# A change to a kernel

A Trainium2 kernel in Tile. Each change is traced through the code before it is run; then its result is given, and at the end why.

## The inputs

From the reference program:

~~~python
D_MODEL = 1024
BATCH = 1
SEQ = 512
DEPTH = 1
HEAD_DIM = 128
DN_HEADS = D_MODEL // 256
DN_WIDTH = DN_HEADS * HEAD_DIM
CONV_WIDTH = 4
CHUNK = 64
SWA_GROUPS = ((128, 1), (512, 4), (2048, 16))
N_GROUPS = 3
SWA_HEADS = D_MODEL // 256
SWA_WIDTH = SWA_HEADS * HEAD_DIM
ROPE_DIM = HEAD_DIM // 4
ROPE_THETA = 500000.0
N_BRANCHES = 2
EPS = 1e-6
NEG_INF = -1e30
IN_SIZES = (3 * DN_WIDTH, DN_WIDTH, DN_HEADS, DN_HEADS,
            N_GROUPS * SWA_WIDTH, N_GROUPS * SWA_WIDTH, N_GROUPS * SWA_WIDTH, SWA_WIDTH,
            N_BRANCHES * D_MODEL)
IN_COLS = sum(IN_SIZES)
DEPTH_2 = 2
N_MEM = 256
GRID_W = 64
Q_BLOCK = 128
NEG_INF_2 = -1e30
D_FF = 2816
MLA_HEADS = 8
MLA_Q_LORA = 256
MLA_KV_LORA = 128
MLA_NOPE = 64
MLA_ROPE = 32
MLA_QK = MLA_NOPE + MLA_ROPE
MLA_V = 64
ROPE_THETA_2 = 10000.0
SWA_HEADS_2 = 4
SWA_KV_HEADS = 2
SWA_GROUP = SWA_HEADS_2 // SWA_KV_HEADS
SWA_DH = 64
SWA_WINDOW = 128
NA_HEADS = 4
NA_DH = 64
NA_KR = 8
NA_KC = 16
MEM_HEADS = 4
def setup_inputs(seed=0):
    out = dict(first_inputs(seed))
    for name, value in second_inputs(seed + 1).items():
        if name != "x":
            out[name + "_2"] = value
    return out
def setup_inputs(seed=0):
    import zlib
    import numpy as np
    out = dict(_drawn_inputs(seed))
    spreads = {}
    factors = {'norm_w': 3.901,
     'dn_dt_bias': 8.0,
     'dn_norm_w': 5.719,
     'q_norm_w': 8.0,
     'k_norm_w': 8.0,
     'ffn1_norm_2': 4.515,
     'mla_q_norm_2': 6.844,
     'mla_kv_norm_2': 3.129,
     'mla_q_gain_2': 6.515,
     'mla_k_gain_2': 6.236,
     'swa_q_gain_2': 8.0,
     'swa_k_gain_2': 8.0,
     'swa_sink_2': 6.525,
     'na_q_gain_2': 8.0,
     'na_k_gain_2': 8.0,
     'mem_norm_x_2': 8.0,
     'mem_norm_m_2': 8.0,
     'mem_q_gain_2': 8.0,
     'mem_k_gain_2': 8.0,
     'ffn2_norm_2': 7.004}
    for name, (base, spread) in spreads.items():
        noise = np.random.default_rng([zlib.crc32(name.encode()), seed]).standard_normal(out[name].shape)
        drawn = base * np.exp(spread * noise) if base else spread * noise
        out[name] = __import__('jax').numpy.asarray(drawn.astype(out[name].dtype))
    for name, factor in factors.items():
        out[name] = (out[name] * factor).astype(out[name].dtype)
    return out
~~~

## The kernel

This version passes the check below. Parts that the changes do not touch are left out, as marked.

~~~python
from contextlib import ExitStack
import numpy as np
import concourse.bass as bass
import concourse.tile as tile
from concourse import mybir
F32 = mybir.dt.float32
F32R = mybir.dt.float32r
BF16 = mybir.dt.bfloat16
AF = mybir.ActivationFunctionType
OP = mybir.AluOpType
AX = mybir.AxisListType
T = 512
D = 1024
KD = D // 128
L2 = 2
FF = 2816
NFF = FF // 128
HFF = NFF // 2
EPS = 1e-6
NEG = -1e30
CH = 2176
def _cols(v, n):
    return np.ascontiguousarray(v.reshape(n, 128).T)
def _ktile(w):
    k, c = w.shape
    return np.ascontiguousarray(w.reshape(k // 128, 128, c).transpose(1, 0, 2)).reshape(128, -1)
def _chunks(w, width):
    return np.stack([_ktile(w[:, i:i + width]) for i in range(0, w.shape[1], width)])
class Packer:
    def __init__(self):
        self.parts, self.at, self.n = [], {}, 0
    def add(self, name, a):
        a = np.asarray(a, np.float32).reshape(128, -1)
        self.at[name] = (self.n, a.shape[1])
        self.parts.append(a)
        self.n += a.shape[1]
    def array(self):
        return np.ascontiguousarray(np.concatenate(self.parts, axis=1))
def _rows(v):
    v = np.asarray(v, np.float32).reshape(1, -1)
    return np.broadcast_to(v, (128, v.shape[1]))
def _rope_tables(theta):
    inv = np.float32(1) / (np.float32(theta) ** (np.arange(0, 32, 2, dtype=np.float32) / np.float32(32)))
    if theta == 500000.0:
        inv = np.float32(theta) ** (-np.arange(0, 32, 2, dtype=np.float32) / np.float32(32))
    ang = np.arange(T, dtype=np.float32)[:, None] * inv[None, :]
    return np.cos(ang).astype(np.float32), np.sin(ang).astype(np.float32)
def _masks_first():
    l = np.arange(128)[:, None]
# ... lines 50 to 52 left out
    for delta in (3, 2, 1, 0, -1, -2, -3):
# ... lines 54 to 57 left out
        else:
            ok = (df >= 1) & (df <= 32)
        parts.append(ok)
    parts.append(df >= 0)
    parts.append((df >= 0) & (df % 4 == 0))
    return np.where(np.stack(parts, 1), np.float32(0), np.float32(NEG)).reshape(128, -1)
def _masks_inverse():
    a = np.arange(128)
    same = (a[:, None] // 64) == (a[None, :] // 64)
    parts = [np.where(same & (a[:, None] <= a[None, :]), 0.0, NEG)]
    for b in (1, 2, 4, 8, 16, 32):
        m = ((a[:, None] // (2 * b)) == (a[None, :] // (2 * b))) & (a[:, None] // b > a[None, :] // b)
        parts.append(np.where(m, -1.0, 0.0))
        if b == 1:
            parts.append(np.where(m.T, -1.0, 0.0))
    return np.stack(parts, 1).reshape(128, 1024)
MASKS = {"maskT": 0, "M1": 1, "M1T": 2, "M2": 3, "M4": 4, "M8": 5, "M16": 6, "M32": 7}
def _bias_swa():
    q = np.arange(128)[:, None, None]
    h = np.arange(4)[None, :, None]
    k = np.arange(384)[None, None, :] - 128
    dist = np.abs(q - k)
    slope = (2.0 ** (-2.0 * (h + 1))).astype(np.float32)
    return np.where(dist <= 128, -slope * dist.astype(np.float32), np.float32(NEG)).astype(np.float32).reshape(128, -1)
# ... lines 82 to 95 left out
def prep(I):
    I = {k: np.asarray(v) for k, v in I.items()}
    A = {}
# ... lines 99 to 105 left out
    for l in range(L2):
# ... lines 107 to 110 left out
        for n, d in (("mla", 64), ("swa", 64), ("na", 64), ("mem", 64)):
            for s in "qk":
                g = I[f"{n}_{s}_gain_2"][l]
                if n == "mla":
# ... lines 115 to 126 left out
    p.add("alog", _rows(np.tile(I["dn_a_log"][0], 4)))
    p.add("dt", _rows(np.tile(I["dn_dt_bias"][0], 4)))
# ... lines 129 to 135 left out
    A["cb"] = _masks_inverse()
    p.add("mask", _masks_first())
    c, s = _rope_tables(500000.0)
    cc = np.concatenate([c, c], 1).reshape(128, 4, 32)
    ss = np.concatenate([-s, s], 1).reshape(128, 4, 32)
    p.add("cos", cc)
    p.add("sin", ss)
    A["c1"] = p.array()
    P1 = p
    p = Packer()
    p.add("swab", _bias_swa())
    c, s = _rope_tables(10000.0)
    p.add("cos", np.concatenate([c, c], 1).reshape(4, 128, 32).transpose(1, 0, 2))
    p.add("sin", np.concatenate([-s, s], 1).reshape(4, 128, 32).transpose(1, 0, 2))
    A["c2"] = p.array()
    P2 = p
    w = I["w_in"][0]
    ba = np.zeros((D, 128), np.float32)
    ba[:, :8] = w[:, 2048:2056]
    A["w_ba"] = _ktile(ba)
    A["w_qkv"] = _chunks(w[:, :1536], 256)
    A["w_dnz"] = _chunks(w[:, 1536:2048], 256)
    o = 2056
    sw = w[:, o:o + 4608].reshape(D, 3, 3, 4, 128).transpose(0, 3, 1, 2, 4).reshape(D, 4608)
    A["w_swa"] = _chunks(sw, 256)
    o += 4608
    A["w_swz"] = _chunks(w[:, o:o + 512], 256)
    o += 512
    A["w_gate"] = _chunks(w[:, o:o + 2048], 256)
    A["w_bdn"] = _chunks(I["w_branch_dn"][0], 512)
    A["w_bsw"] = _chunks(I["w_branch_swa"][0], 512)
    A["w_out"] = _chunks(I["w_out"][0], 256)
    for l in range(L2):
        for n in ("ffn1", "ffn2"):
            w = I[f"{n}_w_in_2"][l]
            w = np.concatenate([w[:, :FF].reshape(D, NFF, 128), w[:, FF:].reshape(D, NFF, 128)], axis=2).reshape(D, -1)
            A[f"{n}_a{l}"] = _chunks(w, 256)
            w = I[f"{n}_w_out_2"][l]
            A[f"{n}_b{l}"] = np.concatenate([_chunks(w[:FF // 2], 128), _chunks(w[FF // 2:], 128)])
        w = I["w_mix_in_2"][l]
        A[f"mixq{l}"] = _ktile(w[:, :256])
        A[f"mixkv{l}"] = _ktile(w[:, 256:384])
        sq = w[:, 416:672].reshape(D, 4, 64)[:, [0, 2, 1, 3]].reshape(D, 256)
        za = np.concatenate([w[:, 384:416], sq, w[:, 672:928]], axis=1)
        A[f"mixA{l}"] = _chunks(za, 272)
        A[f"mixN{l}"] = _chunks(w[:, 928:], 256)
        w = I["mla_w_uq_2"][l]
        A[f"uq{l}"] = np.stack([_ktile(w[:, :384]), _ktile(w[:, 384:])])
        A[f"ukv{l}"] = I["mla_w_ukv_2"][l].reshape(128, 2, 4, 2, 64).transpose(1, 0, 3, 2, 4).reshape(2, 128, 512)
        w = I["w_mix_out_2"][l]
        A[f"mixo_mla{l}"] = _chunks(w[:512], 256)
        A[f"mixo_swa{l}"] = _chunks(w[512:768], 512)
        A[f"mixo_na{l}"] = _chunks(w[768:], 512)
        A[f"memq{l}"] = _chunks(I["mem_w_q_2"][l], 256)
        A[f"memkv{l}"] = _chunks(I["mem_w_kv_2"][l], 256)
        A[f"memo{l}"] = _ktile(I["mem_w_o_2"][l])
        A[f"nab{l}"] = _bias_na(I["na_rel_bias_2"][l])
    A = {k: np.ascontiguousarray(v, np.float32) for k, v in A.items()}
    return A, (P0.at, P1.at, P2.at)
class Prog:
    def __init__(self, ctx, tc, A, at, O):
        self.tc, self.nc, self.A, self.at, self.O = tc, tc.nc, A, at, O
        P = lambda n, b, **k: ctx.enter_context(tc.tile_pool(name=n, bufs=b, **k))
# ... lines 199 to 207 left out
        PS = bass.MemoryType.PSUM
        self.q_acc = P("acc", 3, space=PS)
        self.q_s = P("ss", 2, space=PS)
        self.q_t = P("st", 3, space=PS)
        self.due, self.clock, self.bg = [], 0, []
        self.room(768, raw=3, k=1, p=3, pt=2)
    def room(self, width, **pools):
        if self.scope:
            self.scope.close()
        self.scope = self.ctx.enter_context(ExitStack())
        self.width = width
        for name, bufs in pools.items():
            setattr(self, f"p_{name}", self.scope.enter_context(self.tc.tile_pool(name=f"{name}{width}", bufs=bufs)))
    def start(self):
        self.cst = self.const("cst", self.at[0])
        self.ident = self.c("ident")
        self.ones = self.c("ones")
        self.half = self.p_c.tile([128, 1], F32, name="half")
        self.nc.vector.memset(self.half, -0.5)
    def later(self, n, fn, *a):
        self.due.append((self.clock + n, len(self.due), fn, a))
    def tick(self, steps=1):
        self.clock += 1
        while True:
            run = [d for d in self.due if d[0] <= self.clock]
            if not run:
                break
            d = min(run, key=lambda d: d[0])
            self.due.remove(d)
            d[2](*d[3])
        for _ in range(steps):
            self.step()
    def step(self):
        while self.bg:
            try:
                next(self.bg[0])
                return True
            except StopIteration:
                self.bg.pop(0)
        return False
    def flush(self):
        while self.due:
            self.tick(0)
        while self.step():
            pass
    def const(self, name, at, pool=None):
        n = self.A[name].shape[1]
        t = (pool or self.p_c).tile([128, n], F32, name=name, tag=name)
        self.nc.sync.dma_start(t, self.A[name])
        return t, at
    def c(self, name, src=None):
        t, at = src or self.cst
        o, n = at[name]
        return t[:, o:o + n]
    def b(self, dt=F32):
        return self.p_b.tile([128, 512], dt, name="b", tag="b")
    def p(self):
        return self.p_p.tile([128, self.width], F32, name="p", tag="p")
    def pt(self, dt=F32):
        return self.p_pt.tile([128, self.width], dt, name="pt", tag="pt")
    def x4(self, dt=F32R):
        return self.p_x.tile([128, 4, 512], dt, name="x", tag="x")
    def h(self, dt=F32):
        return self.p_h.tile([128, 4, 512], dt, name="h", tag="h")
    def acc(self):
        return self.q_acc.tile([128, 512], F32, name="acc", tag="acc")
    def ss(self):
        return self.q_s.tile([128, 512], F32, name="ss", tag="ss")
    def st(self):
        return self.q_t.tile([128, 512], F32, name="st", tag="st")
    def small(self, n=32):
        assert n <= 32
        return self.p_s.tile([128, 32], F32, name="s", tag="s", bufs=17)[:, :n]
    def chunk3(self, ap, k, parts=1, low=None):
        nc = self.nc
        low = low or nc.vector
        c = ap.shape[1] // k
        per = k if k * c <= CH // 2 else -(-k // 2)
        hi, lo = [], []
        for k0 in range(0, k, per):
            m = min(per, k - k0) * c
            h = self.p_w.tile([128, CH // 2], F32R, name="wh", tag="wh")
            l = self.p_w.tile([128, CH // 2], F32R, name="wl", tag="wl")
            r = self.p_raw.tile([128, CH // 2], F32, name="raw", tag="raw")
            nc.sync.dma_start(r[:, :m], ap[:, k0 * c:k0 * c + m])
            for i in range(parts):
                s = slice(i * m // parts, (i + 1) * m // parts)
                nc.scalar.activation(h[:, s], r[:, s], AF.Copy)
                low.tensor_tensor(l[:, s], r[:, s], h[:, s].bitcast(F32), op=OP.subtract)
            hi += [h[:, o:o + c] for o in range(0, m, c)]
            lo += [l[:, o:o + c] for o in range(0, m, c)]
        return hi, lo
    def split(self, src, hi, lo, scale=None):
        nc = self.nc
        if scale is None:
            nc.scalar.activation(hi, src, AF.Copy)
            nc.vector.tensor_tensor(lo, src, hi.bitcast(F32), op=OP.subtract)
        else:
            nc.scalar.activation(hi, src, AF.Copy, scale=scale)
            nc.vector.scalar_tensor_tensor(lo, src, scale, hi.bitcast(F32), op0=OP.mult, op1=OP.subtract)
    def gemm_f(self, ps, wh, wl, c0, c1, x, first=True, last=True):
        mm = self.nc.tensor.matmul
        n = len(x)
        for k, (xh, xl) in enumerate(x):
            a, b = wh[k][:, c0:c1], wl[k][:, c0:c1]
            mm(ps, a, xh, start=first and k == 0, stop=False)
            mm(ps, a, xl, start=False, stop=False)
            mm(ps, b, xh, start=False, stop=last and k == n - 1)
    def gemm_f2(self, pa, pb, wh, wl, c0, x, late=1):
        mm = self.nc.tensor.matmul
        n = len(x)
        for ks in (range(n - late), range(n - late, n)):
            for ps, c in ((pa, c0), (pb, c0 + 128)):
                for k in ks:
                    a, b = wh[k][:, c:c + 128], wl[k][:, c:c + 128]
                    mm(ps, a, x[k][0], start=k == 0, stop=False, skip_group_check=True)
                    mm(ps, a, x[k][1], start=False, stop=False, skip_group_check=True)
                    mm(ps, b, x[k][0], start=False, stop=k == n - 1, skip_group_check=True)
    def gemm_t(self, ps, x, sel, wh, wl, c0, c1, ks=None):
        mm = self.nc.tensor.matmul
        n = len(x)
        part = dict(skip_group_check=True) if ks else {}
        for k in ks or range(n):
            a, b = sel(x[k][0]), sel(x[k][1])
            mm(ps, a, wh[k][:, c0:c1], start=k == 0, stop=False, **part)
            mm(ps, a, wl[k][:, c0:c1], start=False, stop=False, **part)
            mm(ps, b, wh[k][:, c0:c1], start=False, stop=k == n - 1, **part)
    def turn(self, ps, src, n=4):
        for i in range(n):
            self.nc.tensor.transpose(ps[:, i * 128:(i + 1) * 128], src(i), self.ident)
    def rsqrt(self, out, ms, scale, eps=EPS):
        n = ms.shape[1]
        self.nc.vector.tensor_scalar(out, ms, scale, eps, op0=OP.mult, op1=OP.add)
        self.nc.gpsimd.tensor_tensor(out, out, self.half.to_broadcast([128, n]), op=OP.pow)
    def norm_split(self, xt, gain, out=None, n=T, parts_first=False):
        return Norm(self, xt, gain, out, n, parts_first)
    def col_sums(self, acc, sels):
        ps = self.st()
        for i, s in enumerate(sels):
            self.nc.tensor.matmul(ps[:, i:i + 1], s(acc), self.ones[:, 0:1], start=True, stop=True)
        return ps[:, :len(sels)]
    def row_ps(self, cols):
        ps = self.ss()
        for i in range(4):
            self.nc.tensor.matmul(ps[:, i * 128:(i + 1) * 128], cols[:, i:i + 1].to_broadcast([128, 128]),
                                  self.ident, start=True, stop=True)
        return ps
    def row(self, cols, R=None):
        ps = self.row_ps(cols)
        if R is None:
            R = self.p_r.tile([128, 512], F32, name="R", tag="R")
        self.nc.scalar.activation(R, ps, AF.Copy)
        return R
    def piped(self, items, lag=2):
        n = len(items)
        for i in range(n + lag + 1):
            for stage, j in ((1, i - lag), (0, i), (2, i - lag - 1)):
                if 0 <= j < n:
                    items[j][stage]()
            yield
    def pipe(self, items, lag=2, steps=1):
        for _ in self.piped(items, lag):
            self.tick(steps)
class Norm:
    def __init__(self, g, xt, gain, out=None, n=T, parts_first=False):
        self.g, self.acc, self.parts, self.n = g, None, [], n
        for k in range(KD):
# ... lines 375 to 377 left out
            g.split(xt(k), xh, xl, gain[:, k:k + 1])
            self.parts.append((xh, xl))
            if not parts_first:
                self.acc = self.add(self.acc, xt(k), None)
# ... lines 382 to 384 left out
        self._rc = self._R = None
    def add(self, acc, x, scale, engine=None):
        g, nc = self.g, self.g.nc
        sq = g.b()[:, :self.n]
        if scale is None:
            nc.scalar.activation(sq, x, AF.Square)
        else:
            nc.scalar.activation(sq, x, AF.Square, scale=scale)
        if acc is None:
            return sq
        (engine or nc.gpsimd).tensor_tensor(acc, acc, sq, op=OP.add)
        return acc
    def cols(self, extra=()):
        if self._rc is None:
            g = self.g
            sels = [nat(i) for i in range(self.n // 128)] + list(extra)
            self._rc = g.p_s.tile([128, 8], F32, name="rc", tag="rc", bufs=3)[:, :len(sels)]
            g.rsqrt(self._rc, g.col_sums(self.acc, sels), 1.0 / D)
        return self._rc
    def row(self):
        if self._R is None:
            self._R = self.g.row(self.cols())
        return self._R
def nat(i):
    return lambda t: t[:, i * 128:(i + 1) * 128]
def mod4(r):
    return lambda t: t[:, r:T:4]
def by_col(t):
    return t.rearrange("p (r c) -> p c r", r=8)
def bc(col, n):
    return col[:, :, None].to_broadcast([128, col.shape[1], n])
def tview(xt):
    return lambda k: xt[k // 4][:, k % 4]
def hs(h):
    return slice(h * 128, (h + 1) * 128)
def v3(t):
    return t.rearrange("p (h i) -> p h i", h=4)
def first_block(g):
    nc, A = g.nc, g.A
    xt = [g.h(), g.h()]
    X = tview(xt)
# ... lines 426 to 434 left out
    C = lambda n: g.c(n, c1)
    cb = g.p_k.tile([128, 8, 128], BF16, name="cb", tag="cb")
# ... lines 437 to 440 left out
    CB = lambda n: cb[:, MASKS[n]][:, None].to_broadcast([128, 4, 128])
    identb = g.p_k.tile([128, 128], BF16, name="identb", tag="identb")
# ... lines 443 to 445 left out
    col = g.p_s.tile([128, 12, 16], F32, name="col", bufs=1)
# ... lines 447 to 450 left out
    def rates():
        rc = norm.cols([mod4(i) for i in range(4)])
        R = norm.row()
        ba = g.b()
        nc.vector.tensor_tensor(ba[:8], psba[:8], R[:8], op=OP.mult)
        g.later(1, rates2, ba)
    def rates2(ba):
        ps = g.st()
# ... lines 459 to 472 left out
    def decays():
        ps = g.st()
        nc.tensor.matmul(ps[:, 0:16], C("tri"), cv(GG), start=True, stop=True)
        nc.tensor.matmul(ps[:, 16:32], C("suf"), cv(GG), start=True, stop=True)
        nc.scalar.activation(col[:, EGC:EGC + 2].rearrange("p a b -> p (a b)"), ps[:, :32], AF.Exp)
        nc.vector.tensor_tensor(cv(FK), cv(EGC), cv(BETA), op=OP.mult)
# ... lines 479 to 508 left out
    S = {}
    egl = g.p_s.tile([128, 4, 2, 4], F32, name="egl", bufs=1)
# ... lines 511 to 530 left out
    def values():
        S["vb"] = g.h()
        for p in range(4):
            ps = g.st()
            g.turn(ps, lambda h: qkv[2][:, h, hs(p)])
            nc.vector.tensor_tensor(v3(S["vb"][:, p]), v3(ps), bc(cp(BETA, p), 128), op=OP.mult)
            yield
    def decay(p):
        G = g.b()
        nc.gpsimd.tensor_tensor(v3(G), C("tri")[:, None].to_broadcast([128, 4, 128]), bc(cp(GG, p), 128), op=OP.mult)
        return G
    def between(p):
        G = decay(p)
        yield
        ps = g.ss()
        nc.tensor.matmul(ps, C("suf"), G, start=True, stop=False)
        nc.tensor.matmul(v3(ps), identb, CB("maskT"), start=False, stop=True)
        dts[p] = g.b()
        nc.scalar.activation(dts[p], ps, AF.Exp)
    def gram(name, p, rhs):
        if name not in S:
            S[name] = g.h()
        ps = g.ss()
        for h in range(4):
            nc.tensor.matmul(ps[:, hs(h)], qkv[1][:, h, hs(p)], rhs[:, h, hs(p)], start=True, stop=True)
        nc.vector.tensor_tensor(S[name][:, p], ps, dts[p], op=OP.mult)
    def key_grams():
        for p in range(4):
            yield from between(p)
            yield
            gram("N", p, S["kb"])
        S.pop("kb")
    def query_grams():
        S["qe"] = g.h()
        G = decay(0)
        for p in range(4):
# ... lines 567 to 572 left out
            if p < 3:
                G = decay(p + 1)
# ... lines 575 to 591 left out
    rc, R = norm.cols(), norm.row()
# ... lines 593 to 597 left out
    for p in range(4):
        N = N4[:, p]
        Ts[p], Us[p] = T4[:, p], g.b()
        ps = g.st()
# ... lines 602 to 607 left out
    def part(t, b, i):
        return t.rearrange("p (h n two b) -> p h n two b", h=4, two=2, b=b)[:, :, :, i]
    def packed(ps, b):
        return ps[:, :256].rearrange("p (h n b) -> p h n b", h=4, b=b)
    def inv_mm(ps, lhsT, rhs):
        for h in range(4):
            nc.tensor.matmul(ps[:, h], lhsT[:, hs(h)], rhs[:, h], start=True, stop=True)
    def inv_x(p, b):
        ps = packed(g.ss(), b)
        inv_mm(ps, N4[:, p], part(Ts[p], b, 0))
        m = cb[:, MASKS[f"M{b}"]].rearrange("p (n two b) -> p n two b", two=2, b=b)[:, :, 0]
        nc.vector.tensor_tensor(part(Xs[p], b, 0), ps, m[:, None].to_broadcast([128, 4, 64 // b, b]), op=OP.mult)
    def inv_tu(p, b):
        X = Xs.pop(p)
# ... lines 622 to 648 left out
    for _ in inverse():
        g.tick()
    g.flush()
    qkv.clear()
    nw4 = g.h()
    for p in range(4):
        ps = g.ss()
        for h in range(4):
            nc.tensor.matmul(ps[:, hs(h)], S["kbg"][:, p, hs(h)], Us[p][:, hs(h)], start=True, stop=True)
        nc.scalar.activation(nw4[:, p], ps, AF.Copy, scale=-1.0)
    S.pop("kbg")
    z4, dnT = g.h(), g.h()
    dng = C("dng")
    def scan():
        St = None
        for p in range(4):
            U = Us.pop(p)
# ... lines 666 to 670 left out
            for c in range(2):
# ... lines 672 to 675 left out
                if not first:
                    for h in range(4):
                        nc.tensor.matmul(psv[r, hs(h)], nw4[:, p, hc(h)], St[:, hs(h)], start=False, stop=True, skip_group_check=True)
                nc.scalar.activation(vn[r], psv[r], AF.Copy)
                if not last:
                    Sn = g.p()[:, :512]
# ... lines 682 to 699 left out
            sq = g.b()
            nc.scalar.activation(sq, pso, AF.Square)
            ms, f = g.small(8), g.small(4)
            rq = cp(RQ, p)
            nc.vector.reduce_sum(ms[:, 0:4], v3(sq), axis=AX.X)
            nc.vector.tensor_tensor(ms[:, 4:8], rq, rq, op=OP.mult)
            nc.vector.tensor_tensor(ms[:, 0:4], ms[:, 0:4], ms[:, 4:8], op=OP.mult)
            g.rsqrt(f, ms[:, 0:4], 1.0 / 128)
            nc.vector.tensor_tensor(f, f, rq, op=OP.mult)
            o = g.b()
            nc.vector.tensor_tensor(v3(o), v3(pso), bc(f, 128), op=OP.mult)
            nc.gpsimd.tensor_tensor(o, o, z4[:, p], op=OP.mult)
            g.later(4, finish, p, o)
    def finish(p, o):
        ps = g.st()
        g.turn(ps, lambda h: o[:, hs(h)])
        dst = dnT.rearrange("p h (r l) -> p h r l", r=4)[:, :, :, p * 32:p * 32 + 32]
        nc.scalar.activation(dst, ps.rearrange("p (h l r) -> p h r l", h=4, r=4), AF.Copy)
    for half in range(2):
        wh, wl = g.chunk3(A["w_dnz"][half], 8)
        for p in range(4):
            ps = g.acc()
            g.gemm_t(ps[:, :256], x, nat(p), wh, wl, 0, 256)
            z = z4[:, p, half * 256:half * 256 + 256]
            nc.scalar.activation(z, ps[:, :256], AF.Silu, scale=rc[:, p:p + 1])
            zv = z.rearrange("p (h d) -> p h d", h=2)
            nc.gpsimd.tensor_tensor(zv, zv, dng[:, None].to_broadcast([128, 2, 128]), op=OP.mult)
            if half == 0 and p == 0:
                g.bg.append(scan())
            g.tick()
    zs4 = g.h()
    xm, xm4 = [g.b() for k in range(4)], None
    for half in range(2):
        wh, wl = g.chunk3(A["w_swz"][half], 8)
        if half == 0:
            xm4 = g.h()
            for k in range(KD):
                xm.append(xm4[:, k - 4]) if k >= 4 else None
                nc.sync.dma_start(xm[k], A["xm"][k])
        for j in range(2):
# ... lines 740 to 743 left out
            nc.scalar.activation(z, z, AF.Silu)
            g.tick(2)
    gn = g.c("norm_w")
    for k in range(KD):
        g.split(xm[k], *x[k], gn[:, k:k + 1])
    R = g.row(rc[:, 4:8])
    swT = g.h()
    def attn_first(hd, q4, k4, v4):
        sc = 128 ** -0.5
        mask = C("mask")
        pso = g.ss()
        for r in range(4):
            s0, s1 = g.ss(), g.ss()
            nc.tensor.matmul(s0, q4[:, 0, hs(r)], k4[:, 0], start=True, stop=True)
            for i in (1, 2):
                nc.tensor.matmul(s1[:, hs(i - 1)], q4[:, i, hs(r)], k4[:, i, hs(r)], start=True, stop=True)
            P = g.p()
            m = g.small(6)
            nc.vector.tensor_tensor_reduce(P[:, :512], s0, mask[:, (3 - r) * 128:(7 - r) * 128], -sc, 3e38, OP.add, OP.min, m[:, 0:1])
            nc.vector.tensor_tensor_reduce(P[:, 512:], s1[:, :256], mask[:, 896:1152], -sc, m[:, 0:1], OP.add, OP.min, m[:, 1:2])
            nc.scalar.activation(P, P, AF.Exp, scale=-1.0, bias=m[:, 1:2], accum_out=m[:, 2:3])
            nc.vector.reciprocal(m[:, 3:4], m[:, 2:3])
            nc.vector.tensor_scalar(P, P, m[:, 3:4], None, op0=OP.mult)
            yield
            t0, t1 = g.st(), g.st()
            PT = g.pt()
            g.turn(t0, lambda i: P[:, hs(i)])
            g.turn(t1, lambda i: P[:, hs(4 + i)], 2)
            nc.scalar.activation(PT[:, :512], t0, AF.Copy)
            nc.vector.tensor_copy(PT[:, 512:], t1[:, :256])
            yield
            for i in range(6):
                v = v4[:, i, 0:128] if i < 4 else v4[:, r, hs(i - 3)]
                nc.tensor.matmul(pso[:, hs(r)], v, PT[:, hs(i)], start=i == 0, stop=i == 5)
        by_r = lambda t: t.rearrange("p (r l) -> p r l", r=4)
        nc.vector.tensor_tensor(by_r(swT[:, hd]), by_r(pso), zs4[:, hd].rearrange("p (l r) -> p r l", r=4), op=OP.mult)
        yield
    gain = {0: C("qg").rearrange("p (g d) -> p g d", g=3), 1: C("kg").rearrange("p (g d) -> p g d", g=3)}
    cos, sin = C("cos").rearrange("p (r d) -> p r d", r=4), C("sin").rearrange("p (r d) -> p r d", r=4)
    heads = {}
    def prepare(ys, blocks, qk):
        n = len(qk)
        ms, f = g.small(4 * n), g.small(4 * n)
        y4 = lambda t: t.rearrange("p (r b d) -> p r b d", r=2, b=2)
        for i in range(2):
            y = y4(ys[i])[:, :, qk[0]:qk[-1] + 1]
            sv = y4(g.b())[:, :, :n]
            nc.scalar.activation(sv, y, AF.Square)
            nc.vector.reduce_sum(ms[:, i * 2 * n:(i + 1) * 2 * n].rearrange("p (r b) -> p r b", r=2), sv, axis=AX.X)
        g.rsqrt(f, ms, 1.0 / 128)
        for r in range(4):
            for jj, j in enumerate(qk):
                i = blocks[j][1]
                y = y4(ys[r // 2])[:, r % 2, j]
                nc.vector.scalar_tensor_tensor(y, y, f[:, r * n + jj:r * n + jj + 1], gain[i // 3][:, i % 3], op0=OP.mult, op1=OP.mult)
        for i in range(2):
            y = y4(ys[i])[:, :, qk[0]:qk[-1] + 1]
            co = cos[:, 2 * i:2 * i + 2, None].to_broadcast([128, 2, n, 32])
            si = sin[:, 2 * i:2 * i + 2, None].to_broadcast([128, 2, n, 32])
            tv = g.b()[:, :64 * n].rearrange("p (r b d) -> p r b d", r=2, b=n)
            nc.gpsimd.tensor_tensor(tv[..., 0:16], y[..., 16:32], si[..., 0:16], op=OP.mult)
            nc.gpsimd.tensor_tensor(tv[..., 16:32], y[..., 0:16], si[..., 16:32], op=OP.mult)
            nc.gpsimd.tensor_tensor(y[..., 0:32], y[..., 0:32], co, op=OP.mult)
            nc.gpsimd.tensor_tensor(y[..., 0:32], y[..., 0:32], tv, op=OP.add)
    def place(ys, blocks, qk):
        for j in qk:
            hd, i = blocks[j]
            ps = g.st()
            g.turn(ps, lambda r: ys[r // 2].rearrange("p (r b d) -> p r b d", r=2, b=2)[:, r % 2, j])
            nc.scalar.activation(heads[hd][i // 3][:, i % 3], ps, AF.Copy)
    for ci in range(18):
        wh, wl = g.chunk3(A["w_swa"][ci], 8)
        blocks = [divmod(2 * ci + j, 9) for j in range(2)]
        for hd, i in blocks:
            if i == 0:
                heads[hd] = (g.h(), g.h(), g.h())
        qk = [j for j in range(2) if blocks[j][1] < 6]
        ys = [g.b(), g.b()] if qk else []
        for r in range(4):
            ps = g.acc()
            g.gemm_t(ps[:, :256], x, nat(r), wh, wl, 0, 256)
            if qk:
                c = slice(qk[0] * 128, qk[-1] * 128 + 128)
                y = ys[r // 2].rearrange("p (r n) -> p r n", r=2)[:, r % 2]
                nc.scalar.activation(y[:, c], ps[:, c], AF.Copy, scale=rc[:, 4 + r:5 + r])
            for j, (hd, i) in enumerate(blocks):
                if i >= 6:
                    nc.scalar.activation(heads[hd][2][:, r, hs(i - 6)], ps[:, hs(j)], AF.Copy, scale=rc[:, 4 + r:5 + r])
            g.tick()
        if qk:
            prepare(ys, blocks, qk)
            g.later(4, place, ys, blocks, qk)
        for hd, i in blocks:
            if i == 8:
                g.bg.append(attn_first(hd, *heads[hd]))
    parts = {}
    def branch(i, src):
        hi, lo = g.h(F32R), g.h(F32R)
        for k in range(4):
            g.split(src[:, k], hi[:, k], lo[:, k])
        parts[i] = [(hi[:, k], lo[:, k]) for k in range(4)]
    sig = []
    for m in range(8):
        wh, wl = g.chunk3(A["w_gate"][m], 8)
        for j in range(2):
            ps = g.acc()
            g.gemm_f(ps, wh, wl, j * 128, j * 128 + 128, x)
            k = 2 * m + j
            if k % 4 == 0:
                sig.append(g.h())
            s = sig[k // 4][:, k % 4]
            nc.vector.tensor_tensor(s, ps, R, op=OP.mult)
            nc.scalar.activation(s, s, AF.Sigmoid)
            if k == 9:
                branch(0, dnT)
            if k == 13:
                branch(1, swT)
            g.tick(2)
    g.flush()
    merged = []
    for half in range(2):
        wd = g.chunk3(A["w_bdn"][half], 4)
        ws = g.chunk3(A["w_bsw"][half], 4)
        for j in range(4):
# ... lines 868 to 878 left out
            g.split(a, mh, ml)
            merged.append((mh, ml))
    xt = [g.h(), g.h()]
    X = tview(xt)
# ... lines 883 to 885 left out
        wh, wl = g.chunk3(A["w_out"][m], 8)
        pa, pb = g.acc(), g.acc()
        g.gemm_f2(pa, pb, wh, wl, 0, merged, 2 if m == 0 else 1)
        for j, ps in enumerate((pa, pb)):
# ... lines 890 to 892 left out
def ffn(g, name, l, xt, x, row, done=None):
    nc, A = g.nc, g.A
    X = tview(xt)
    wa, wb = A[f"{name}_a{l}"], A[f"{name}_b{l}"]
    for half in range(2):
        hh, hl = [g.h(F32R) for _ in range(3)], [g.h(F32R) for _ in range(3)]
        hv = [(hh[f // 4][:, f % 4], hl[f // 4][:, f % 4]) for f in range(HFF)]
        for f in range(HFF):
# ... lines 901 to 904 left out
            R = row()
# ... lines 906 to 910 left out
            g.split(t, *hv[f])
            g.tick()
        for d in range(KD):
            wh, wl = g.chunk3(wb[half * KD + d], HFF)
            cuts = (0, 256, T) if done and half and d == KD - 1 else (0, T)
            for c in map(slice, cuts, cuts[1:]):
# ... lines 917 to 919 left out
                if done and half:
                    done(d, c)
            g.tick()
class Attn:
    def __init__(self, g, nh, d, qT, kT, v, o, window=None, bias=None, sink=None, done=None, by_head=False, per=1):
        self.g, self.nh, self.d, self.qT, self.kT, self.v, self.o = g, nh, d, qT, kT, v, o
        self.window, self.bias, self.sink, self.done, self.by_head = window, bias, sink, done, by_head
        self.st, self.per, self.step = {}, per, nh // per
    def items(self):
        order = [(h, i) for h in range(self.nh) for i in range(4)] if self.by_head else [(i, h) for i in range(4) for h in range(self.nh // self.per)]
        return [tuple((lambda f, a=a, b=b: (lambda: f(a, b)))(f) for f in (self.scores, self.turn, self.values)) for a, b in order]
    def tile_head(self, a, b):
        return (b, a) if self.by_head else (a, b)
    def scores(self, a, b):
# ... lines 934 to 938 left out
        if b == 0:
            self.st[a] = g.small(32)
            self.bt = self.bias(i) if self.bias else None
        m, w, per = self.st[a], n * 128, self.per
        s = g.ss()[:, :per * w]
        for j in range(per):
            sj = s[:, j * w:(j + 1) * w]
            q, k = self.qT(h + j * self.step, i), self.kT(h + j * self.step)
# ... lines 947 to 953 left out
        P = g.p()
        mx, l = (m[:, o + b:o + b + (per - 1) * self.step + 1:self.step] for o in (0, n_in))
        if self.bt:
            nc.vector.tensor_tensor_reduce(P[:, :w], s, self.bt(h, lo, hi), -1.0,
                                           self.sink[:, h:h + 1] if self.sink is not None else 3e38, OP.add, OP.min, mx)
            nc.scalar.activation(P[:, :w], P[:, :w], AF.Exp, scale=-1.0, bias=mx, accum_out=l)
        else:
            nc.vector.tensor_reduce(mx, s.rearrange("p (j k) -> p j k", j=per) if per > 1 else s, axis=AX.X, op=OP.max, negate=True)
            for j in range(per):
                c = slice(j * w, (j + 1) * w)
                nc.scalar.activation(P[:, c], s[:, c], AF.Exp, bias=mx[:, j:j + 1], accum_out=l[:, j:j + 1])
        self.st[a, b] = P
    def turn(self, a, b):
        g, nc = self.g, self.g.nc
        i, h = self.tile_head(a, b)
        lo, hi = self.window(i)
        n = (hi - lo) * self.per
        P = self.st.pop((a, b))
        t = g.st()
        g.turn(t, lambda k: P[:, hs(k)], n)
        PT = g.pt()
        if self.per > 1:
            nc.vector.tensor_copy(PT[:, :n * 128], t[:, :n * 128])
        else:
            nc.scalar.activation(PT[:, :n * 128], t[:, :n * 128], AF.Copy)
        self.st[a, b] = PT
    def values(self, a, b):
# ... lines 981 to 984 left out
        PT = self.st.pop((a, b))
# ... lines 986 to 1007 left out
class Latent:
    def __init__(self, g, q, k, v):
        self.g, self.q, self.k, self.v, self.st = g, q, k, v, {}
        self.acc, self.o = None, None
    def items(self):
        return [tuple((lambda f=f, h=h, n=n: f(h, n)) for f in (self.scores, self.turn, self.values)) for h in range(8) for n in range(4)]
    def scores(self, h, i):
        g, nc = self.g, self.g.nc
        if (h % 2, i) == (0, 0):
            self.st["m", h // 2] = g.small(16)
        m, n = self.st["m", h // 2], 2 * i + h % 2
        mx, l = m[:, n:n + 1], m[:, 8 + n:9 + n]
        s = g.ss()
        nc.tensor.matmul(v3(s), self.q[h // 4][:96, i, hs(h % 4)], self.k[h // 4][:96, :, hs(h % 4)], start=True, stop=True)
        P = g.p()
        nc.vector.tensor_reduce(mx, s, axis=AX.X, op=OP.max, negate=True)
        self.last = nc.scalar.activation(P, s, AF.Exp, bias=mx, accum_out=l)
        self.st[h, i] = P
    def turn(self, h, n):
        g, nc = self.g, self.g.nc
        i, b = n - n % 2, n % 2
        t = g.st()
        for k in range(2):
            for j in range(2):
                nc.tensor.transpose(t[:, hs(2 * k + j)], self.st[h, i + j][:, hs(2 * b + k)], g.ident)
        hi, lo = g.pt(F32R), g.pt(F32R)
        g.split(t, hi, lo)
        self.st["t", h, n] = hi, lo
    def values(self, h, n):
# ... lines 1037 to 1040 left out
        ps = self.ps[:, i * 256:i * 256 + 256]
        P = self.st.pop(("t", h, n))
# ... lines 1043 to 1068 left out
    def out(self, gain):
        g, nc = self.g, self.g.nc
        rc = g.small(4)
        g.rsqrt(rc, g.col_sums(self.acc, [nat(i) for i in range(4)]), 1.0 / 512)
        ps = g.row_ps(rc)
        hi, lo, parts = g.h(F32R), g.h(F32R), []
        for k in range(4):
            o = self.o[:, k]
            nc.vector.tensor_tensor(o, o, ps, op=OP.mult)
            parts.append((hi[:, k], lo[:, k]))
            g.split(o, *parts[-1], gain[:, k:k + 1])
        return parts
def near(i):
    return max(i - 1, 0), min(i + 2, 4)
def head_norm(g, z, nh, d):
    nc = g.nc
    sq = g.b()[:, :nh * d]
    zv, sv = z.rearrange("p (h d) -> p h d", h=nh), sq.rearrange("p (h d) -> p h d", h=nh)
    m = g.small(2 * nh)
    nc.scalar.activation(sq, z, AF.Square)
    nc.vector.reduce_sum(m[:, :nh], sv, axis=AX.X)
    g.rsqrt(m[:, nh:2 * nh], m[:, :nh], 1.0 / d)
    nc.vector.tensor_tensor(zv, zv, bc(m[:, nh:2 * nh], d), op=OP.mult)
def gain_col(g, name, l, scale):
    t = g.small(1)
    g.nc.vector.scalar_tensor_tensor(t, g.c(f"{name}qg{l}"), scale, g.c(f"{name}kg{l}"), op0=OP.mult, op1=OP.mult)
    return t
def rope_tables(g, c2, l, s, tab):
    gain = g.c(f"mla{s}r{l}")
    nc = g.nc
    cos = g.c("cos", c2).rearrange("p (i d) -> p i d", i=4)
    sin = g.c("sin", c2).rearrange("p (i d) -> p i d", i=4)
    nc.gpsimd.tensor_tensor(tab[:, 0], cos, gain[:, None].to_broadcast([128, 4, 32]), op=OP.mult)
    nc.gpsimd.tensor_tensor(tab[:, 1, :, 0:16], sin[:, :, 0:16], gain[:, None, 16:32].to_broadcast([128, 4, 16]), op=OP.mult)
    nc.gpsimd.tensor_tensor(tab[:, 1, :, 16:32], sin[:, :, 16:32], gain[:, None, 0:16].to_broadcast([128, 4, 16]), op=OP.mult)
    return tab
def rope(g, y, tab, i, nh):
    nc = g.nc
    tv = g.b()[:, :nh * 32].rearrange("p (h d) -> p h d", h=nh)
    co = tab[:, 0, i:i + 1].to_broadcast([128, nh, 32])
    nc.gpsimd.tensor_tensor(tv[..., 0:16], y[..., 16:32], tab[:, 1, i:i + 1, 0:16].to_broadcast([128, nh, 16]), op=OP.mult)
    nc.gpsimd.tensor_tensor(tv[..., 16:32], y[..., 0:16], tab[:, 1, i:i + 1, 16:32].to_broadcast([128, nh, 16]), op=OP.mult)
    nc.gpsimd.tensor_tensor(y, y, co, op=OP.mult)
    nc.gpsimd.tensor_tensor(y, y, tv, op=OP.add)
class MemKV:
    def __init__(self, g, l):
        nc, A = g.nc, g.A
# ... lines 1116 to 1118 left out
        def X(k):
            if k % 2 == 0:
                self.raw = g.b()
                nc.sync.dma_start(self.raw, A["mem"][:, k * 256:(k + 2) * 256])
            return self.raw[:, (k % 2) * 256:(k % 2) * 256 + 256]
# ... lines 1124 to 1127 left out
    def project(self, kv):
        g, nc, z = self.g, self.g.nc, self.v if kv else self.k
        wh, wl = g.chunk3(g.A[f"memkv{self.l}"][kv], 8)
        for i in range(2):
            ps = g.acc()
            g.gemm_t(ps[:, :256], self.norm.parts, nat(i), wh, wl, 0, 256)
            nc.scalar.activation(z[:, i * 256:(i + 1) * 256], ps[:, :256], AF.Copy, scale=self.norm.cols()[:, i:i + 1])
            g.tick()
        if kv == 0:
            head_norm(g, z, 8, 64)
            g.later(4, self.turn)
    def turn(self):
        g = self.g
        ps = g.st()
        g.turn(ps, lambda n: self.k[:, (n % 2) * 256 + (n // 2) * 128:(n % 2) * 256 + (n // 2) * 128 + 128])
        self.kT = g.b(F32R), g.b(F32R)
        g.split(ps, *self.kT)
def mixer(g, l, xt, c2):
    nc, A = g.nc, g.A
    X = tview(xt)
# ... lines 1148 to 1153 left out
    def latent(k, ps, gain):
        sq = g.b()
        nc.scalar.activation(sq, ps, AF.Square)
        g.split(ps, chi[:, k], clo[:, k], gain)
        sqs.append(sq)
    wh, wl = g.chunk3(A[f"mixq{l}"], 8)
# ... lines 1160 to 1165 left out
    wh, wl = g.chunk3(A[f"mixkv{l}"], 8)
    ps = g.acc()
    g.gemm_f(ps, wh, wl, 0, 128, x)
    latent(2, ps, g.c(f"mlakv{l}"))
    rc = g.p_s.tile([128, 8], F32, name="rc", tag="rc", bufs=3)
    ps = g.st()
# ... lines 1172 to 1174 left out
    fc = g.p_s.tile([128, 8], F32, name="fc", tag="fc", bufs=1)
    def latent_norms():
        ps = g.st()
# ... lines 1178 to 1189 left out
    kr = g.p_s.tile([128, 4, 32], F32, name="kr", tag="kr", bufs=1)
# ... lines 1191 to 1193 left out
        wh, wl = nw
# ... lines 1195 to 1208 left out
    def turned(z, c, hi, lo, gain=None):
        ps = g.st()
        g.turn(ps, lambda i: z[:, i, hs(c)])
        g.split(ps, hi, lo, gain)
# ... lines 1213 to 1219 left out
    def group(name, o, i, k0):
        m, sq = g.small(2), g.b()
        nc.scalar.activation(sq[:, :256], o[:, i, :256], AF.Square, accum_out=m[:, 0:1])
        g.rsqrt(m[:, 1:2], m[:, 0:1], 1.0 / 256)
        nc.vector.tensor_scalar(o[:, i, :256], o[:, i, :256], m[:, 1:2], None, op0=OP.mult)
        if name == "na":
            turns.append((name, o, i, k0))
        else:
            g.later(3, group_turn, name, o, i, k0)
    def group_turn(name, o, i, k0):
        if name not in parts:
            t = g.h(F32R) if name == "na" else g.p_k.tile([128, 4, 512], F32R, name="og", tag="og")
            parts[name] = [(t[:, k], t[:, 2 + k]) for k in range(2)]
        ps = g.st()
# ... lines 1234 to 1246 left out
    def swa_bias(j):
        return lambda h, lo, hi: swab[:, h, (lo - j + 1) * 128:(hi - j + 1) * 128]
# ... lines 1249 to 1252 left out
    tabs = g.p_k.tile([128, 2, 2, 4, 32], F32, name="tabs", tag="tabs")
# ... lines 1254 to 1257 left out
    def na_tile(c, j, y):
        ps = g.st()
        g.turn(ps, lambda i: y[:, hs(i)])
        k = 2 * c + j
        dst = zn[:, :, hs(k)] if c < 2 else znv[:, :, hs(j)]
        nc.vector.tensor_tensor(dst, v3(ps), bc(rc[:, 4:8], 128), op=OP.mult)
        if k == 3:
            for i in range(4):
                head_norm(g, zn[:, i], 8, 64)
# ... lines 1267 to 1269 left out
    def vpart(i, hh):
        return zs[:, i, 256:] if hh else znv[:, i, 256:]
    def split_values(hh):
        mv[hh] = g.h(F32R)
        for i in range(4):
            z = mv[hh][:, i].rearrange("p (a b d) -> p a b d", a=2, b=4)
            v = vpart(i, hh).rearrange("p (a b d) -> p a b d", a=2, b=2)
            nc.scalar.activation(z[:, :, 0::3], v, AF.Copy)
            nc.gpsimd.tensor_tensor(z[:, :, 1:3], v, z[:, :, 0::3].bitcast(F32), op=OP.subtract)
    def heads_out(y, dst, i, q):
        ps = g.st()
        for h in range(4):
            nc.tensor.transpose(ps[:96, hs(h)], y[:, h * 96:(h + 1) * 96], g.ident)
        if q:
            nc.scalar.activation(dst[:96, i], ps[:96], AF.Copy, scale=qcol[:96])
        else:
            nc.vector.tensor_copy(dst[:96, i], ps[:96])
    h4 = lambda t: t.rearrange("p (h d) -> p h d", h=4)
    kk = g.p_s.tile([128, 4, 32], F32, name="kk", tag="kk", bufs=1)
    ks = g.small(4)
    uw = {}
    def queries(hh, i):
        if i == 0:
            mq[hh] = g.x4(F32) if hh else g.h()
            uw["q"] = g.chunk3(A[f"uq{l}"][hh], 2)
        wq, q = uw["q"], mq[hh]
        y = g.b()[:, :384]
        ps = g.acc()
        g.gemm_t(ps[:, :384], cq, nat(i), *wq, 0, 384)
        nc.scalar.activation(y, ps[:, :384], AF.Copy, scale=fc[:, i:i + 1])
        head_norm(g, y, 4, 96)
        rope(g, h4(y)[:, :, 64:], tq, i, 4)
        g.later(3, heads_out, y, q, i, True)
# ... lines 1303 to 1312 left out
        ps = g.acc()
# ... lines 1314 to 1317 left out
        ps = g.acc()
# ... lines 1319 to 1328 left out
    def mla_prep(items):
        for f, hh, i in items:
            f(hh, i)
            yield
    g.bg.append(mla_prep([(queries, 0, i) for i in range(4)]))
    for c in range(3):
        wh, wl = nw
# ... lines 1336 to 1346 left out
    def out_proj(name):
        w, x = A[f"mixo_{name}{l}"], parts[name]
        n = 8 // len(x)
        for m in range(KD // n):
            wh, wl = g.chunk3(w[m], len(x))
            for j in range(n):
                ps, d = g.ss(), n * m + j
                g.gemm_f(ps, wh, wl, j * 128, j * 128 + 128, x)
                nc.vector.tensor_tensor(X(d), X(d), ps, op=OP.add)
                yield
    def na_bias(j):
        lo, hi = near(j)
        t = [g.b()[:, :384] for h in range(4)]
        for h in range(4):
            nc.sync.dma_start(t[h][:, :(hi - lo) * 128], A[f"nab{l}"][j][:, h, (lo - j + 1) * 128:(hi - j + 1) * 128])
        return lambda h, lo, hi: t[h][:, :(hi - lo) * 128]
    g.bg.append(mla_prep([(f, hh, i) for f, hh in ((keys, 0), (queries, 1), (keys, 1)) for i in range(4)]))
# ... lines 1364 to 1378 left out
    def rest():
        yield
        split_values(1)
        for n, t in enumerate(turns):
            g.later(1 + n, group_turn, *t)
        for _ in range(20):
            yield
        yield from out_proj("na")
# ... lines 1387 to 1401 left out
def memory(g, l, xt, mem):
    nc, A = g.nc, g.A
    X = tview(xt)
    norm = g.norm_split(X, g.c(f"mem_norm_x{l}"))
    wh, wl = g.chunk3(A[f"memq{l}"][0], 8)
    qT = g.h(F32R)
    gq = gain_col(g, "mem", l, 0.125)
    def place(i, z):
        ps = g.st()
        g.turn(ps, lambda hp: z[:, hs(hp)], 2)
        g.split(ps[:, :256].rearrange("p (k t) -> p k t", k=2), qT[:, :2, hs(i)], qT[:, 2:, hs(i)], gq)
    def query(i, ps):
        z = g.b()[:, :256]
        nc.scalar.activation(z, ps[:, :256], AF.Copy, scale=norm.cols()[:, i:i + 1])
        head_norm(g, z, 4, 64)
        g.later(2, place, i, z)
# ... lines 1418 to 1428 left out
    def turned(i):
        ps = g.st()
        g.turn(ps, lambda c: o[:, i, hs(c)], 2)
        kv = ps[:, :256].rearrange("p (k t) -> p k t", k=2)
        g.split(kv, hi[:, 0:2, hs(i)], lo[:, 0:2, hs(i)])
        if i == 1:
            g.bg.append(out(0))
    def out(hf):
        if not w:
            w["o"] = g.chunk3(A[f"memo{l}"], 2)
        c = slice(hf * 256, hf * 256 + 256)
        parts = [(hi[:, k, c], lo[:, k, c]) for k in range(2)]
        for k in range(KD):
            ps = g.acc()[:, :256]
            g.gemm_f(ps, *w["o"], k * 128, k * 128 + 128, parts)
            nc.vector.tensor_tensor(X(k)[:, c], X(k)[:, c], ps, op=OP.add)
            yield
# ... lines 1446 to 1449 left out
    ps = g.ss()
# ... lines 1451 to 1457 left out
def last_norm(g, xt, gain):
    nc = g.nc
    X = tview(xt)
# ... lines 1461 to 1473 left out
        ps, rc = g.st(), g.small(2)
# ... lines 1475 to 1478 left out
        ps, R = g.ss()[:, c], g.b()[:, c]
# ... lines 1480 to 1488 left out
def second_block(g, xt):
    nc = g.nc
    X = tview(xt)
# ... lines 1492 to 1495 left out
    for l in range(L2):
# ... lines 1497 to 1502 left out
        if l + 1 < L2:
            gg = g.p_s.tile([128, 8], F32, name="gg", tag="gg", bufs=1)
# ... lines 1505 to 1523 left out
def body(tc, A, at, O):
    with ExitStack() as ctx:
        g = Prog(ctx, tc, A, at, O)
        second_block(g, first_block(g))
def kernel(**inputs):
# ... lines 1529 to 1533 left out
    A = {k[3:]: nc.dram_tensor(k, v.shape, mybir.dt.from_np(v.dtype), kind="ExternalInput").ap() for k, v in arrays.items()}
    O = {"out": nc.dram_tensor("out_0", (KD, 128, T), F32, kind="ExternalOutput").ap()}
# ... lines 1536 to 1541 left out
~~~

## The check

Each version is built for the chip and then run in the instruction-level simulator with its race detector on. The run must end, and the outputs must be finite and agree with the reference within bounds. A version can fail by a data race, a semaphore race, a deadlock, NaN or inf, wrong values, a read of memory that it has not written, or a refusal by the build. The simulator fills memory that was never written with NaN and refuses most reads of bytes that still belong to an earlier tile. Tile gives a tile its slot at its first write; tiles of one tag take their slots in the order in which the code first writes them, while other ready work may be reordered; a deadlock over slots is found when the kernel is built.

## Change 1, to the kernel above

~~~diff
--- before.py
+++ after.py
@@ -157,7 +157,7 @@
     A["w_dnz"] = _chunks(w[:, 1536:2048], 256)
     o = 2056
     sw = w[:, o:o + 4608].reshape(D, 3, 3, 4, 128).transpose(0, 3, 1, 2, 4).reshape(D, 4608)
-    A["w_swa"] = _chunks(sw, 256)
+    A["w_swa"] = _chunks(sw, 512)
     o += 4608
     A["w_swz"] = _chunks(w[:, o:o + 512], 256)
     o += 512
@@ -282,7 +282,7 @@
         nc = self.nc
         low = low or nc.vector
         c = ap.shape[1] // k
-        per = k if k * c <= CH // 2 else -(-k // 2)
+        per = -(-k // -(-2 * k * c // CH))
         hi, lo = [], []
         for k0 in range(0, k, per):
             m = min(per, k - k0) * c
@@ -781,26 +781,25 @@
     gain = {0: C("qg").rearrange("p (g d) -> p g d", g=3), 1: C("kg").rearrange("p (g d) -> p g d", g=3)}
     cos, sin = C("cos").rearrange("p (r d) -> p r d", r=4), C("sin").rearrange("p (r d) -> p r d", r=4)
     heads = {}
+    y4 = lambda t: t.rearrange("p (b d) -> p b d", b=4)
     def prepare(ys, blocks, qk):
         n = len(qk)
         ms, f = g.small(4 * n), g.small(4 * n)
-        y4 = lambda t: t.rearrange("p (r b d) -> p r b d", r=2, b=2)
-        for i in range(2):
-            y = y4(ys[i])[:, :, qk[0]:qk[-1] + 1]
-            sv = y4(g.b())[:, :, :n]
-            nc.scalar.activation(sv, y, AF.Square)
-            nc.vector.reduce_sum(ms[:, i * 2 * n:(i + 1) * 2 * n].rearrange("p (r b) -> p r b", r=2), sv, axis=AX.X)
+        for r in range(4):
+            sv = y4(g.b())[:, :n]
+            nc.scalar.activation(sv, y4(ys[r])[:, qk[0]:qk[-1] + 1], AF.Square)
+            nc.vector.reduce_sum(ms[:, r * n:(r + 1) * n], sv, axis=AX.X)
         g.rsqrt(f, ms, 1.0 / 128)
         for r in range(4):
             for jj, j in enumerate(qk):
                 i = blocks[j][1]
-                y = y4(ys[r // 2])[:, r % 2, j]
+                y = y4(ys[r])[:, j]
                 nc.vector.scalar_tensor_tensor(y, y, f[:, r * n + jj:r * n + jj + 1], gain[i // 3][:, i % 3], op0=OP.mult, op1=OP.mult)
-        for i in range(2):
-            y = y4(ys[i])[:, :, qk[0]:qk[-1] + 1]
-            co = cos[:, 2 * i:2 * i + 2, None].to_broadcast([128, 2, n, 32])
-            si = sin[:, 2 * i:2 * i + 2, None].to_broadcast([128, 2, n, 32])
-            tv = g.b()[:, :64 * n].rearrange("p (r b d) -> p r b d", r=2, b=n)
+        for r in range(4):
+            y = y4(ys[r])[:, qk[0]:qk[-1] + 1]
+            co = cos[:, r:r + 1].to_broadcast([128, n, 32])
+            si = sin[:, r:r + 1].to_broadcast([128, n, 32])
+            tv = g.b()[:, :32 * n].rearrange("p (b d) -> p b d", b=n)
             nc.gpsimd.tensor_tensor(tv[..., 0:16], y[..., 16:32], si[..., 0:16], op=OP.mult)
             nc.gpsimd.tensor_tensor(tv[..., 16:32], y[..., 0:16], si[..., 16:32], op=OP.mult)
             nc.gpsimd.tensor_tensor(y[..., 0:32], y[..., 0:32], co, op=OP.mult)
@@ -809,30 +808,29 @@
         for j in qk:
             hd, i = blocks[j]
             ps = g.st()
-            g.turn(ps, lambda r: ys[r // 2].rearrange("p (r b d) -> p r b d", r=2, b=2)[:, r % 2, j])
+            g.turn(ps, lambda r: y4(ys[r])[:, j])
             nc.scalar.activation(heads[hd][i // 3][:, i % 3], ps, AF.Copy)
-    for ci in range(18):
+    for ci in range(9):
         wh, wl = g.chunk3(A["w_swa"][ci], 8)
-        blocks = [divmod(2 * ci + j, 9) for j in range(2)]
+        blocks = [divmod(4 * ci + j, 9) for j in range(4)]
         for hd, i in blocks:
             if i == 0:
                 heads[hd] = (g.h(), g.h(), g.h())
-        qk = [j for j in range(2) if blocks[j][1] < 6]
-        ys = [g.b(), g.b()] if qk else []
+        qk = [j for j in range(4) if blocks[j][1] < 6]
+        ys = [g.b() for r in range(4)] if qk else []
         for r in range(4):
             ps = g.acc()
-            g.gemm_t(ps[:, :256], x, nat(r), wh, wl, 0, 256)
+            g.gemm_t(ps, x, nat(r), wh, wl, 0, 512)
             if qk:
                 c = slice(qk[0] * 128, qk[-1] * 128 + 128)
-                y = ys[r // 2].rearrange("p (r n) -> p r n", r=2)[:, r % 2]
-                nc.scalar.activation(y[:, c], ps[:, c], AF.Copy, scale=rc[:, 4 + r:5 + r])
+                nc.scalar.activation(ys[r][:, c], ps[:, c], AF.Copy, scale=rc[:, 4 + r:5 + r])
             for j, (hd, i) in enumerate(blocks):
                 if i >= 6:
                     nc.scalar.activation(heads[hd][2][:, r, hs(i - 6)], ps[:, hs(j)], AF.Copy, scale=rc[:, 4 + r:5 + r])
-            g.tick()
+            g.tick(2 if r < 3 else 3)
         if qk:
             prepare(ys, blocks, qk)
-            g.later(4, place, ys, blocks, qk)
+            g.later(2, place, ys, blocks, qk)
         for hd, i in blocks:
             if i == 8:
                 g.bg.append(attn_first(hd, *heads[hd]))
~~~

### Trace

1. The hunks in order.
 - `prep`: `w_swa` goes from 18 chunks of 256 columns to 9 of 512.
 - `chunk3`: new formula for `per`; it sets how many `wh`/`wl`/`raw` tiles a chunk takes.
 - `prepare`: four `ys` tiles of [128, 4, 128], with `ms`, `f`, `cos` and `sin` indexed by `r`; tags `b` and `s`.
 - `place`: the turn reads `y4(ys[r])[:, j]` into a `st` bank.
 - Projection loop: 9 trips, 4 blocks a trip, `acc` bank 512 wide, ticks of 2, 2, 2 and 3 steps, and `place` delayed by 2 ticks instead of 4.

2. `chunk3` arithmetic. For k=8, c=512: `-2*k*c // CH` = -8192 // 2176 = -4, so the divisor is 4 and `per` = -(-8 // 4) = 2. Then m = 2*512 = 1024, below `CH // 2` = 1088. Other callers: 8×256 gives 2 pieces of 4; 8×272 gives 4352/2176 = 2 exactly, pieces of 4, m=1088; 11×128 gives 2, `per` 6; 4×512 gives `per` 2; 2×1024 gives `per` 1; totals of 1024 or less stay whole. All of these equal the old values, so only `w_swa` changes.

3. Can four `wh` pieces be live at once? All four are needed for each of the four `r`. The `p_w` count is in a line left out. The branch merge holds `wd` (2 pieces) and `ws` (2 pieces) before its `j` loop, although the loop's uses are left out; that points to at least four slots. `raw=3` suffices, since each raw tile is released after its own split. No fault follows from the printed lines.

4. Shapes. `ps` is [128, 512] fp32, 2048 bytes, one whole bank, which is the limit the Trainium skill's PSUM page gives for a matmul output. `gemm_t` starts at k=0 and stops at k=7. In `prepare`, n is at most 4, so `small(16)` passes the assert of 32. `reduce_sum` takes [128, n, 128] to [128, n]. `cos[:, r:r + 1].to_broadcast([128, n, 32])` matches `y[..., 0:32]`. The column order of `f`, r*n+jj, is the order in which `ms` is filled. The GpSimd operands are SBUF tiles (`ys`, `cos`, `sin`, `tv`, and in `g.rsqrt` `f` and `half`), so the rule that GpSimd has no PSUM access is kept.

5. Is `qk` contiguous in every trip? The i values per trip are: ci=0: 0-3; ci=1: 4-7; ci=2: 8,0,1,2; ci=3: 3-6; ci=4: 7,8,0,1; ci=5: 2-5; ci=6: 6,7,8,0; ci=7: 1-4; ci=8: 5,6,7,8. The three v blocks separate any two q/k runs, so each `qk` is one run: [0..3], [0,1], [1..3], [0..2], [2,3], [0..3], [3], [0..3], [0]. The slice `c` covers exactly the columns read later.

6. Slots of `h` and `b`. At ci=3, r=0 writes `heads[1][2]` (i=6) before `attn_first(0)` has taken a step, and `place` writes q of head 1 at tick 2. Five head tiles are then live, with dnT and zs4 making seven. The gate phase at k=13 already holds four `sig`, four branch tiles and swT, nine. The pool therefore covers it. For `b`, four old `ys` and two new ones live together where four did before; the count is in a line left out, so nothing is concluded.

7. Does every attention start after its last q/k block has been placed? `later(2, ...)` fires in the second tick after the trip; `tick` runs due items first, then the steps. `attn_first(hd)` is appended at the end of the trip holding i=8.
 - Head 0: i=5 in ci=1, placed at tick 2 of ci=2; appended after ci=2. In order.
 - Head 1: i=3..5 in ci=3, placed in ci=4; appended after ci=4. In order.
 - Head 2: i=2..5 in ci=5, placed in ci=6; appended after ci=6. In order.
 - Head 3: i=5 is block 32, ci=8, j=0; i=8 is block 35, also ci=8. Both are queued at the same trip's end.

8. Follow head 3. Let the clock be C after the last tick of ci=8. `place` for i=5 is due at C+2, and `attn_first(3)` joins `g.bg`. The next tick is the gate loop's `g.tick(2)` at m=0, j=0: the clock becomes C+1, `d[0] <= self.clock` is false for C+2, and two steps run. The first step of head 3 issues `nc.tensor.matmul(s1[:, hs(i - 1)], q4[:, i, hs(r)], k4[:, i, hs(r)], ...)` for i=2. Block i=5 is `heads[3][5 // 3][:, 5 % 3]`, that is `k4[:, 2]`. Its only writer is the `place` of the next tick.

9. Could the background list be late enough to hide this? `attn_first` takes nine steps (two per `r`, and one). Nine steps run per trip: head 0 in ci=3, head 1 in ci=5, head 2 in ci=7, if the scan is done before ci=3. Before the loop, 8 + 8 = 16 steps are given, and 27 more by the end of ci=2, so 43 go to the scan. By the end of ci=8 the total is 16 + 81 = 97, and 27 are needed by heads 0 to 2. Head 3 would be held back only if the scan took more than 70 steps, over 17 per `p`. Its body is partly left out, but it has four `p` with two `c` each; such a length is implausible.

10. Was the distance kept in the earlier loop? There i=5 of head 3 was block 32 at ci=16, placed in the fourth tick of ci=17, and the attention was appended after that tick. The new four-block trip puts blocks 32 and 35 together and loses that gap.

11. What the read meets. `heads[3][1]` already has a slot: i=3 and 4 of ci=7 were placed in ci=8 and wrote `[:, 0]` and `[:, 1]`. The row `[:, 2]` of that slot is not written under this tile; it holds bytes of an earlier `h` tile, or nothing. Tile orders dependencies by the order of the code, so the later `place` becomes a write that waits for this read, not a producer of it. No wait can supply the data.

12. Remaining place: `y4` now sits outside `prepare` and is defined before both users, so the name resolves. The `ys` captured by `later` are per-call arguments, not a rebound name.

13. Weighing. The slot counts are open but show no cycle. The early read of `k4[:, 2]` for head 3 follows from the emission order on every schedule. The forecast is a read of bytes never written in that tile, refused by the simulator as unwritten or still an earlier tile's.

Verdict before the run: it reads memory that it has not written, or goes out of bounds (chance of passing: 4 in 100).

### Result

The version read memory that it had not written, or went out of bounds.

~~~text
RuntimeError: Attempt to read data for sbuf tensor h_3560 (id: 418) accessed memory that's potentially conflicting with
  - h_2523 (line 271, 
~~~

## Trying a fix

Steps 7, 8 and 11 found this. `h_3560` is likely head 3's k tile, and `h_2523` an earlier `h` tile overlapping its unwritten row; the message is cut after line 271. `place` must run before the first step of `attn_first(3)`; a delay of 1 supplies that.

~~~diff
--- before.py
+++ after.py
@@ -831,5 +831,5 @@
         if qk:
             prepare(ys, blocks, qk)
-            g.later(2, place, ys, blocks, qk)
+            g.later(1, place, ys, blocks, qk)
         for hd, i in blocks:
             if i == 8:
~~~

The gate loop's first tick makes the clock C+1, runs `place`, and only then steps the attention, so `k4[:, 2]` has its writer first. Each `place` moves one tick earlier, so q and k tiles take `h` slots slightly sooner. The failing version got through the build, and the peak of live head tiles appears unchanged. Left-out scan lines and anything hidden behind the stopped run remain the risk, a modest one. Chance of passing: 88 in 100.

The patched version passed the check.

The pass confirms that placing at the next tick, before any background step, supplies the missing row; the patched version was not run on a chip. It is a cure, and keeps the nine wide trips. It gives up one tick between `prepare` and `place` in every trip, though only the last needed it. Delaying the `g.bg.append` of `attn_first` until after `place` would be another place to mend. The tries' reading of the two `h` tiles is marked as likely and rests on the printed code.

## Why change 1 failed

The rule comes from the check: most reads of bytes that still belong to an earlier tile are refused, and this one was. Order comes from the code, so a write issued later cannot feed the read. Before the change, block 32 came at `ci` 16 and was placed in trip 17, before the attention was appended. By the code, a chip would score stale bytes as keys (not run).

The trace in hindsight. Steps 7 and 8 decided it, and step 11 gave the mechanism; they hold. So do the recounts: nine steps per trip, nine per head, 16 + 81 = 97 by the end of `ci` 8. Step 9 guessed the length of `scan`, whose body is partly left out; the refusal agrees with the guess. Steps 3 and 6 left the `wh` and `b` counts open; change 1 got through the build, where a deadlock over slots is found, and the patched version, whose `place` comes one tick sooner, passes, so those slots suffice. No second fault showed.

To carry over. When a loop is regrouped into larger trips while writes are deferred by ticks, check for every consumer queued at a trip's end that each deferred write is issued before the consumer's step that first reads it, the final trip above all. Here the first step already reads `k4[:, 2]`.
